# A change to a kernel

A Trainium2 kernel in raw Bass. Each change is traced through the code before it is run; then its result is given, and at the end why.

## The inputs

From the reference program:

~~~python
D_MODEL = 1024
BATCH = 1
SEQ = 512
DEPTH = 2
N_MIXERS = 2
QK_DIM = 64
V_DIM = 2 * QK_DIM
N_HEADS = D_MODEL // V_DIM
ROPE_DIM = QK_DIM // 4
ROPE_THETA = 500000.0
Q_BLOCK = 128
POOL_WINDOWS = (2, 4, 8, 16)
N_POOL_GROUPS = len(POOL_WINDOWS)
POOL_GROUP = D_MODEL // N_POOL_GROUPS
D_FF = 4 * D_MODEL
EPS = 1e-6
LAMBDA_STD = 0.1
kernel_name = "hybrid_diffattn_multiscale_pool_encoder"
_drawn_inputs = setup_inputs
def setup_inputs(seed: int = 0) -> dict:
    key = jax.random.key(seed)
    ks = jax.random.split(key, 20)
    n_attn = (DEPTH + N_MIXERS - 1) // N_MIXERS
    n_pool = DEPTH // N_MIXERS
    f32 = jnp.float32
    nrm = lambda k, shape, s: jax.random.normal(k, shape, f32) * s
    x = jax.random.normal(ks[0], (BATCH, SEQ, D_MODEL), f32)
    offsets = jax.random.randint(ks[1], (BATCH, 1), 0, 4096, dtype=jnp.int32)
    positions = (offsets + jnp.arange(SEQ, dtype=jnp.int32)[None, :]).astype(jnp.int32)
    return {
        "x": x,
        "positions": positions,
        "norm_mix": 1.0 + nrm(ks[2], (DEPTH, D_MODEL), 0.05),
        "norm_mlp": 1.0 + nrm(ks[3], (DEPTH, D_MODEL), 0.05),
        "attn_w_qkv": nrm(ks[4], (n_attn, D_MODEL, 3 * D_MODEL), D_MODEL ** -0.5),
        "attn_w_o": nrm(ks[5], (n_attn, N_HEADS * V_DIM, D_MODEL), (N_HEADS * V_DIM) ** -0.5),
        "attn_q_gain": 1.0 + nrm(ks[6], (n_attn, QK_DIM), 0.05),
        "attn_k_gain": 1.0 + nrm(ks[7], (n_attn, QK_DIM), 0.05),
        "attn_lam_q1": nrm(ks[8], (n_attn, QK_DIM), LAMBDA_STD),
        "attn_lam_k1": nrm(ks[9], (n_attn, QK_DIM), LAMBDA_STD),
        "attn_lam_q2": nrm(ks[10], (n_attn, QK_DIM), LAMBDA_STD),
        "attn_lam_k2": nrm(ks[11], (n_attn, QK_DIM), LAMBDA_STD),
        "attn_sub_gain": 1.0 + nrm(ks[12], (n_attn, V_DIM), 0.05),
        "pool_w": nrm(ks[13], (n_pool, N_POOL_GROUPS, POOL_GROUP, POOL_GROUP), POOL_GROUP ** -0.5),
        "pool_scale": 0.5 + nrm(ks[14], (n_pool, D_MODEL), 0.05),
        "mlp_w1": nrm(ks[15], (DEPTH, D_MODEL, D_FF), D_MODEL ** -0.5),
        "mlp_w2": nrm(ks[16], (DEPTH, D_FF, D_MODEL), D_FF ** -0.5),
    }
def setup_inputs(seed=0):
    import zlib
    import numpy as np
    out = dict(_drawn_inputs(seed))
    spreads = {}
    factors = {'attn_lam_k1': 8.0, 'attn_lam_q2': 8.0}
    for name, (base, spread) in spreads.items():
        noise = np.random.default_rng([zlib.crc32(name.encode()), seed]).standard_normal(out[name].shape)
        drawn = base * np.exp(spread * noise) if base else spread * noise
        out[name] = __import__('jax').numpy.asarray(drawn.astype(out[name].dtype))
    for name, factor in factors.items():
        out[name] = (out[name] * factor).astype(out[name].dtype)
    return out
~~~

## The kernel

This version passes the check below. Parts that the changes do not touch are left out, as marked.

~~~python
import math
from contextlib import ExitStack
import numpy as np
import concourse.bass as bass
from concourse import mybir
F32 = mybir.dt.float32
F32R = mybir.dt.float32r
I32 = mybir.dt.int32
ALU = mybir.AluOpType
ACT = mybir.ActivationFunctionType
AX = mybir.AxisListType
P = 128
D = 1024
S = 512
DFF = 4096
QK = 64
VD = 128
NH = D // VD
ROPE = QK // 4
# ... lines 20 to 26 left out
NT = S // P
BANK = 512
SLAB = 8 * BANK
PIECE = SLAB // 4
# ... lines 31 to 34 left out
PAD = max(WINDOWS) // 2
BW = P + 2 * PAD
STEPS = NH * NT
PROJ = ((0, 0), (1, 0), (2, 0), (0, 1), (1, 1), (2, 1))
AHEAD = 3
SUMMED = (8, 5, 7)
# ... lines 41 to 48 stand in the diff
    ((29, (0, 1, 2)), (30, (3,))),
    ((30, (0, 1)), (31, (2,)), (33, (3,))),
    ((31, (0, 1, 2)), (32, (3,)), (33, (4,))))
# ... lines 52 to 60 left out
FILL = filler_steps()
# ... lines 62 to 64 left out
LAST = STEPS + 6
MAP_BANKS = 2
def side_turns():
    seq = [(-1, "q", 0), (-1, "k", 0)]
    for i in range(1, LAST):
        h, phase = divmod(i, NT)
        if phase == 1 and h + 1 < NH:
            seq.append((i, "q", h + 1))
        if phase == 2 and h + 1 < NH:
            seq.append((i, "k", h + 1))
# ... lines 75 to 80 stand in the diff
WO0 = 6
MLP0 = WO0 + 2
H_AT = (0, 2, 1, 3, 4, 5, 6, 7)
POOLS = MLP0 + NB
MLP1 = POOLS + 1
HALF_T = S // 2
# ... lines 87 to 89 left out
NP = len(PRODUCTS)
P1, P7, P6, P5, P2, P3, P4 = range(NP)
PRODUCT_BANK = (4, 6, 0, 2, 4, 6, 2)
# ... lines 93 to 105 left out
NU = len(UNITS)
# ... lines 107 to 126 left out
def build_trunk(nc, x, positions, norm_mix, norm_mlp, w_qkv, w_o, q_gain, k_gain, lam_q1, lam_k1,
                lam_q2, lam_k2, sub_gain, pool_w, pool_scale, w1, w2, out):
    ctx = ExitStack()
    with ctx:
# ... lines 131 to 146 left out
        def inside(base, *wanted):
            made = []
            for name, shape, dt in wanted:
                made.append(at(name, shape, dt, base))
                base += size(shape)
            return made
        def sem(name):
            return ctx.enter_context(nc.semaphore(name))
# ... lines 155 to 163 left out
        scratch = region(34)
# ... lines 165 to 179 left out
        acc = inside(v_region, *[(f"acc{i}", [P, 2, BANK], F32) for i in range(NP)])
        late = v_region + NP * 4 * 1024
        t_shape = [P, 2, BANK]
        lt1, lt2, lt4, r_bc, band_hi, band_lo, band_f, inv_cnt = inside(
            late, ("lt1", t_shape, F32), ("lt2", t_shape, F32), ("lt4", t_shape, F32), ("r_bc", [P, S], F32),
            ("band_hi", [P, NG, 3, BW], F32R), ("band_lo", [P, NG, 2, BW], F32R), ("band_f", [P, 3, BW], F32),
            ("inv_cnt", [P, S], F32))
        lt1_lo, lt2_lo, lt4_lo = inside(late, *[(f"{n}_lo", t_shape, F32R) for n in ("lt1", "lt2", "lt4")])
        nsum, nsq, diag = inside(v_region + P7 * 4 * 1024, ("nsum", [P, S], F32), ("nsq", [P, 4, S], F32),
                                 ("diag", [P, S], F32))
        lb = inside(w_at[3], *[(f"lb{n}", t_shape, F32) for n in PIECES])
        lb_lo = inside(w_at[3], *[(f"lb{n}_lo", t_shape, F32R) for n in PIECES])
        b_hi = inside(w_at[1], *[(f"b_hi{k}", t_shape, F32R) for k in range(4)])
        w2_raw = dict(zip(PIECES, lb)) | {T3: lb[1], T1: lt1, T2: lt2, T4: lt4}
        w2_lo = dict(zip(PIECES, lb_lo)) | {T3: lb_lo[1], T1: lt1_lo, T2: lt2_lo, T4: lt4_lo}
        early, later = slice(0, HALF_T), slice(HALF_T, S)
        u_part = {A11: u_raw[:, 0:2, early], "A21": u_raw[:, 0:2, later], A12: u_raw[:, 2:4, early],
                  A22: u_raw[:, 2:4, later]} | {n: s_raw[:, k, :, :] for k, n in enumerate(S_ORDER)}
        u_part_hi = {A11: u_hi[:, 0:2, early], S3: u_hi[:, 0:2, later], A12: u_hi[:, 2:4, early],
# ... lines 199 to 208 stand in the diff
        x_sq, lam_in, lam_t, ropet, in_rows, pos_rows, posi = inside(
            scratch, ("x_sq", [P, NT, D], F32),
            ("lam_in", [P, 4, QK], F32), ("lam_t", [P, 2, QK], F32), ("ropet", [P, 16, NT * HALF], F32),
            ("in_rows", [P, P], F32), ("pos_rows", [P, P], F32), ("posi", [P, P], I32))
        qs0, qs1, qs2, qs3, qsq0, qsq1, rt0, rt1 = inside(
            x_region, *[(f"qs{k}", [P, S], F32) for k in range(4)], ("qsq0", [P, S], F32), ("qsq1", [P, S], F32),
            ("rt0", [P, 2 * NT, ROPE], F32), ("rt1", [P, 2 * NT, ROPE], F32))
        qs, qsq, rt = [qs0, qs1, qs2, qs3], [qsq0, qsq1], [rt0, rt1]
        (val1,) = inside(x_region, ("val1", [P, 2, NT, BANK], F32R))
        val = [val0, val1]
        ident = sb("ident", [P, P])
# ... lines 220 to 250 left out
        pair = [ctx.enter_context(nc.psum_tensor(f"pair{k}", [P, 2, BANK], F32)) for k in range(2)]
        bank = [pair[k // 2][:, k % 2, :] for k in range(4)]
        bank += [ctx.enter_context(nc.psum_tensor(f"bank{k}", [P, BANK], F32)) for k in range(4, 8)]
# ... lines 254 to 302 left out
        turn_lo_done = sem("turn_lo_done")
        side_turned = sem("side_turned")
# ... lines 305 to 311 stand in the diff
        wo_ready = sem("wo_ready")
        wo_added = sem("wo_added")
# ... lines 314 to 366 left out
        def reach(t):
            b0, b1 = max(t * P - PAD, 0), min(t * P + P + PAD, S)
            c0 = b0 - (t * P - PAD)
# ... lines 370 to 376 stand in the diff
        def turn_bank(what, n):
            return bank[2 + n % 2] if what == "map" else bank[4]
        def turn_scale(what):
            if what == "map":
                return 1.0
            if what == "o":
                return sub_col[:, 0:1]
            return qk_col[:, 0:1] if what == "q" else qk_col[:, 1:2]
# ... lines 385 to 392 left out
        def w1_piece(b, k):
            layer, j = divmod(b, NB)
# ... lines 395 to 402 left out
        def _(sp):
# ... lines 404 to 407 left out
            def load(slab, k, src, width=PIECE):
# ... lines 409 to 412 left out
                sp.dma_start(dst, src).then_inc(raw_loaded[k], 16)
# ... lines 414 to 453 left out
            ov = out.rearrange("a (t p) d -> p (a t) d", p=P)
            for n, (t, nh) in enumerate(UNITS[:-1]):
                sp.wait_ge(y_added, y_at(2 * NB - 1) + n + 1)
                sp.dma_start(ov[:, t, nh * BANK:(nh + 1) * BANK], sum_part((t, nh))).then_inc(stored[n % 4], 16)
            t, nh = UNITS[-1]
            for k in range(2):
                sp.wait_ge(y_added, y_at(2 * NB - 1) + NU + k)
                half = slice(k * BANK // 2, (k + 1) * BANK // 2)
# ... lines 462 to 466 left out
        def _(pool):
# ... lines 468 to 484 left out
            T = [ropet[:, n, :] for n in range(16)]
            ang, whole, rem, low, turns_, part, cnt = T[4], T[5], T[6], T[7], T[8], T[9], T[10]
# ... lines 487 to 549 left out
            def qk_square(n):
# ... lines 551 to 553 left out
                g.tensor_tensor(qsq[n % 2][:], qs[n % 4][:], qs[n % 4][:], ALU.mult).then_inc(qk_squared, 1)
            def qk_root(n):
# ... lines 556 to 559 left out
                if n >= 2 * NT:
                    link(root)
                    half, which, t = n // 8, n // 4 % 2, n % 4
                    r = qk_r[:, n % 2, :].rearrange("p (h m) -> p h m", m=2).unsqueeze(3).to_broadcast([P, 4, 2, QK])
                    dst = qkn[:, 4 * half:4 * half + 4, which, t, :].rearrange("p h (m d) -> p h m d", m=2)
                    root = g.tensor_tensor(dst, qs[n % 4][:].rearrange("p (h m d) -> p h m d", h=4, m=2), r, ALU.mult)
                root.then_inc(qk_r_done, 1)
            qk_square(0)
            for n in range(1, 2 * NT):
                qk_square(n)
# ... lines 570 to 586 stand in the diff
                    if X_ADDED[c] == i:
                        pool.wait_ge(y_kept, c + 1)
                        pool.wait_ge(x_summed, c + 1)
                        g.tensor_tensor(y_part[:, c, :], y_part[:, c, :], x_kept[:, c, :], ALU.add).then_inc(x_added, 1)
                    if X_SUMMED[c] == i:
                        pool.wait_ge(proj_done, NT * WO0)
                        g.tensor_tensor(x_kept[:, c, :], f32(hT_hi[:, c, :]), f32(hT_lo[:, c, :]), ALU.add)\
# ... lines 594 to 600 left out
            def norm_sums(m):
                for c in range(SUMMED[m]):
# ... lines 603 to 610 left out
                    g.tensor_tensor(nsum[:], first_sum, nsq[:, c % 4, :], ALU.add).then_inc(n_summed, 1)
# ... lines 612 to 634 left out
            def band(gi):
# ... lines 636 to 646 left out
                for t in [*range(hw), *range(S - hw + 1, S)]:
                    cnt = min(t + hw, S) - max(t - hw, 0)
                    tile, col = band_tile(t // P), t % P + PAD
# ... lines 650 to 653 left out
                for t in (0, 1, NT - 1):
                    b0, b1, cols = reach(t)
# ... lines 656 to 684 left out
        def _(act):
# ... lines 686 to 688 left out
            def split_hi(s, k, slot):
                act.wait_ge(raw_loaded[k], s * 16 + 16)
                wait_used(act, s - 2)
                if s >= WO0:
                    a.activation(w_hi[slot][:, k * PIECE:(k + 1) * PIECE], raw[k][:], ACT.Copy).then_inc(w_hi_done, 1)
                    return
                for c in range(2):
                    cols = slice(c * BANK, (c + 1) * BANK)
# ... lines 697 to 699 left out
            def w1_hi(b, k):
# ... lines 701 to 705 left out
                a.activation(w_hi[0][:, k * PIECE:(k + 1) * PIECE], raw[k][:], ACT.Copy).then_inc(w_hi_done, 1)
            def pool_w_hi(k):
                act.wait_ge(raw_loaded[k], POOLS * 16 + 16)
                act.wait_ge(y_ready, y_at(NB - 1))
                a.activation(pw_hi[:, k, :], raw[k][:, 0:2 * GW], ACT.Copy).then_inc(w_hi_done, 1)
            def w2_hi(b, n):
# ... lines 712 to 724 left out
                a.activation(b_hi[home][:], w2_raw[n][:], ACT.Copy).then_inc(w2_hi_done, 1)
            def h_hi(n):
                t, half = n // 2, n % 2
# ... lines 728 to 748 left out
            def qk_copy(n, src, tile):
# ... lines 750 to 754 left out
                a.activation(qs[n % 4][:], src[:], ACT.Copy, scale=in_r[:, n % NT:n % NT + 1]).then_inc(qk_copied, 1)
            def v_hi_part(half, t, src, tile):
                act.wait_ge(proj_done, tile + 1)
                if half:
                    act.wait_ge(qk_ready, 4 * NT)
                a.activation(val[half][:, 0, t, :], src[:], ACT.Copy, scale=in_r[:, t:t + 1]).then_inc(v_hi_done, 1)
            def keep_turn(what, n):
# ... lines 762 to 769 stand in the diff
                if what in "qk" and n >= 2:
                    act.wait_ge(scored, NT * (n - 1))
                a.activation(hi, turn_bank(what, n)[:], ACT.Copy, scale=turn_scale(what)).then_inc(side_kept, 1)
# ... lines 773 to 785 left out
            for s in range(AHEAD):
                for t in range(NT):
# ... lines 788 to 802 left out
                    else:
                        v_hi_part(0, t, bank[tile % 4], tile)
                        if t == 1:
                            act.wait_ge(cols_ready, 1)
                            keep_turn("q", 0)
                        if t == 2:
                            keep_turn("k", 0)
# ... lines 810 to 812 left out
            def exps(i):
# ... lines 814 to 819 left out
                                 accum_out=lsum[:, i, m:m + 1]).then_inc(exp_done, 1)
                act.wait_ge(exp_done, 2 * i + 1)
# ... lines 822 to 828 stand in the diff
                        act.wait_ge(x_summed, c + 1)
                        act.wait_ge(wo_ready, c + 1)
                        a.activation(y_part[:, c, :], bank[6 + f % 2][:], ACT.Copy).then_inc(y_kept, 1)
                if 2 <= i < STEPS + 2:
# ... lines 833 to 840 stand in the diff
                    elif TAKE[f] == i:
                        v_hi_part(1, f - F_V, bank[6 + f % 2], NT * AHEAD + f)
# ... lines 843 to 852 left out
            def norm_hi(m, c):
                norm_ready(m, c)
                a.activation(hT_hi[:, c, :], xT[:, c, :], ACT.Copy, scale=gcol[:, m, c:c + 1]).then_inc(n_hi, 1)
            def norm_square(m, c):
# ... lines 857 to 861 left out
                a.activation(nsq[:, c % 4, :], xT[:, c, :], ACT.Square).then_inc(n_squared, 1)
            for c in range(NC):
                norm_tile(0, c)
            def spread_copy(m):
                act.wait_ge(n_spread, m + 1)
                a.activation(r_bc[:], bank[(6 + 4 * m) % 8][:], ACT.Copy).then_inc(n_rbc, 1)
            def square(b, f):
                act.wait_ge(z_done, b * CH + f + 1)
                a.activation(u_raw[:, f, :], u_raw[:, f, :], ACT.Square).then_inc(u_done, 1)
            def part_hi(b, n):
# ... lines 872 to 875 left out
                a.activation(u_part_hi[n], u_part[n], ACT.Copy).then_inc(u_hi_done, 1)
            def norm_diag(layer):
                act.wait_ge(n_r, 2 * layer + 1)
                for t in range(NT):
                    a.activation(diag[:, t * P:(t + 1) * P], ident[:], ACT.Copy, scale=st_r[:, t:t + 1]).then_inc(n_diag, 1)
# ... lines 881 to 924 left out
            def plain_up(b):
# ... lines 926 to 932 left out
                for f in range(CH):
                    square(b, f)
                    act.wait_ge(u_done, b * CH + f + 1)
                    a.activation(u_hi[:, f, :], u_raw[:, f, :], ACT.Copy).then_inc(u_hi_done, 1)
# ... lines 937 to 950 left out
            def pool_hi(gi):
# ... lines 952 to 954 left out
                for t in range(NT):
                    a.activation(zn_hi[:, gi % 2, t, :],
                                 bank[(2 * gi + t // 2 + 4) % 8][:, t % 2 * GW:(t % 2 + 1) * GW],
                                 ACT.Copy, scale=st_r[:, t:t + 1]).then_inc(zn_hi_done, 1)
# ... lines 959 to 974 left out
        def _(dve):
# ... lines 976 to 982 left out
            def h_lo(n):
                t, half = n // 2, n % 2
# ... lines 985 to 988 left out
            def split_lo(s, k, slot):
                dve.wait_ge(w_hi_done, s * 4 + (k + 1))
                if s >= WO0:
                    cols = slice(k * PIECE, (k + 1) * PIECE)
# ... lines 993 to 995 left out
                for c in range(2):
                    cols = slice(k * PIECE + c * BANK, k * PIECE + (c + 1) * BANK)
# ... lines 998 to 1019 left out
            def input_squares(t):
                dve.wait_ge(x_loaded[t], 16)
                v.tensor_tensor_reduce(out=x_sq[:, t, :], in0=x_nat[:, t, :], in1=x_nat[:, t, :], scale=1.0, scalar=0.0,
                                       op0=ALU.mult, op1=ALU.add, accum_out=in_ss[:, t:t + 1]).then_inc(sq_done, 1)
# ... lines 1024 to 1040 left out
            v.tensor_scalar(in_v[:], in_ss[:], 1.0 / D, EPS, ALU.mult, ALU.add).then_inc(v_done, 1)
# ... lines 1042 to 1056 left out
            def qk_norm(n):
                half, which, t = n // 8, n // 4 % 2, n % 4
                dve.wait_ge(qk_r_done, n + 1)
                full, turn = [P, 4, 2, QK], [P, 4, 2, ROPE]
# ... lines 1061 to 1074 left out
            def v_lo_part(half, t, src):
                dve.wait_ge(v_hi_done, NT * half + t + 1)
# ... lines 1077 to 1079 left out
            def turn_lo(what, n):
                hi, lo = turn_dst(what, n)
                src = turn_bank(what, n)[:]
                if what == "map":
                    dve.wait_ge(turn_kept, n + 1)
                    v.tensor_tensor(lo, src, f32(hi), ALU.subtract).then_inc(turn_lo_done, 1)
                    return
                dve.wait_ge(side_kept, SIDE_NO[what, n] + 1)
                v.scalar_tensor_tensor(lo, src, turn_scale(what), f32(hi), ALU.mult, ALU.subtract)\
                    .then_inc(side_lo_done, 1)
# ... lines 1090 to 1097 left out
            for s in range(AHEAD):
                for t in range(NT):
# ... lines 1100 to 1111 left out
                    if n == 2 * NT:
                        turn_lo("q", 0)
                    if n == 2 * NT + 2:
                        turn_lo("k", 0)
                if s == 1:
                    finish_columns()
            def maxima(i):
                dve.wait_ge(scored, i + 1)
                if i >= 2:
# ... lines 1121 to 1134 stand in the diff
            def mix_factor(i):
                dve.wait_ge(mix_rooted, i + 1)
                dve.wait_ge(l0_scaled, i + 1)
                v.tensor_tensor(mixc[:, i % 2, :], l0n[:, i % 2, :], rl1[:, i % 2:i % 2 + 1], ALU.mult)\
                    .then_inc(mix_known, 1)
            def combine(i):
                q = i % 2
                dve.wait_ge(mix_known, i + 1)
# ... lines 1143 to 1167 stand in the diff
                    link(v.tensor_reduce(o_ss[:], osq[:].rearrange("p (t d) -> p t d", t=NT), AX.X, ALU.add))
# ... lines 1169 to 1174 stand in the diff
                    if TAKE[f] + 2 == i:
                        qk_norm(2 * NT + f)
                for s, steps in SPLIT.items():
# ... lines 1178 to 1180 left out
            def add_wo(c):
                dve.wait_ge(wo_ready, NC + c + 1)
                dve.wait_ge(x_added, c + 1)
                v.tensor_tensor(xT[:, c, :], y_part[:, c, :], bank[c][:], ALU.add).then_inc(wo_added, 1)
            def norm_lo(m, c):
# ... lines 1186 to 1192 stand in the diff
                    norm_lo(0, c - 1)
            norm_lo(0, NC - 1)
            def norm_v(m):
                dve.wait_ge(n_stat, NT * (m + 1))
                v.tensor_scalar(st_v[:, 0:NT], bank[(7 + 4 * ((m + 1) // 2)) % 8][:, 0:NT], 1.0 / D, EPS, ALU.mult, ALU.add)\
                    .then_inc(n_v, 1)
            def hidden(b, f):
                dve.wait_ge(h1_ready, b * CH + f + 1)
                v.scalar_tensor_tensor(u_raw[:, f, :], up_bank(b, f)[:], 0.0, r_bc[:], ALU.max, ALU.mult)\
                    .then_inc(z_done, 1)
            def part_sum(b, n):
# ... lines 1204 to 1207 left out
                elif n == S1:
                    dve.wait_ge(u_done, CH * b + CH)
                    one, two, op = "A21", A22, ALU.add
# ... lines 1211 to 1222 left out
            def gather(b, idx, tt):
                done = 2 * idx + tt + 1
                dve.wait_ge(y_ready, y_at(b) + done)
                src = bank[(PRODUCT_BANK[idx] + tt + 4 * (b // NB)) % 8][:]
# ... lines 1227 to 1319 left out
            def finish_unit(b, n):
# ... lines 1321 to 1324 left out
                v.tensor_tensor(dst, dst, bank[(4 + n % 4 + 4 * (b // NB)) % 8][:], ALU.add).then_inc(y_added, 1)
            def add_turned(c):
                dve.wait_ge(xt_turned, c + 1)
                v.tensor_tensor(xT[:, c, :], xT[:, c, :], bank[c % 4][:], ALU.add).then_inc(xt_added, 1)
            def add_old(n):
                dve.wait_ge(xo_turned, n + 1)
                dst = sum_part(UNITS[n])
                v.tensor_tensor(dst, dst, bank[4 + n % 4][:], ALU.add).then_inc(xo_added, 1)
# ... lines 1333 to 1368 left out
            def rest_of_sum():
                for k, c in enumerate((6, 7)):
# ... lines 1371 to 1373 left out
                    v.tensor_tensor(nsq[:, 1, :], nsq[:, 1, :], nsq[:, c % 4, :], ALU.add).then_inc(pool_rest, 1)
                dve.wait_ge(n_summed, ADDED[2])
                dve.wait_ge(pool_rest, 2)
                v.tensor_tensor(nsum[:], nsum[:], nsq[:, 1, :], ALU.add).then_inc(pool_total, 1)
# ... lines 1378 to 1380 left out
            def pool_lo(gi):
                for t in range(NT):
# ... lines 1383 to 1385 left out
                    v.scalar_tensor_tensor(zn_lo[:, gi % 2, t, :],
                                           bank[(2 * gi + t // 2 + 4) % 8][:, t % 2 * GW:(t % 2 + 1) * GW],
                                           st_r[:, t:t + 1], f32(zn_hi[:, gi % 2, t, :]),
                                           ALU.mult, ALU.subtract).then_inc(zn_lo_done, 1)
            def pool_add(c):
                dve.wait_ge(pooled, c + 1)
                v.scalar_tensor_tensor(xT[:, c, :], bank[(c + 4) % 8][:], gcol[:, 3, c:c + 1], xT[:, c, :],
                                       ALU.mult, ALU.add).then_inc(pool_added, 1)
# ... lines 1394 to 1428 left out
            for k, half in enumerate((slice(0, BANK // 2), slice(BANK // 2, BANK))):
# ... lines 1430 to 1432 left out
                src = bank[(4 + (NU - 1 - 3 * k) % 4 + 4 * (b // NB)) % 8]
                v.tensor_tensor(dst, dst, src[:, half], ALU.add).then_inc(y_added, 1)
        @block.tensor
        def _(pe):
            def mm(o, lhsT, rhs, start=False, stop=False, **kw):
                return nc.tensor.matmul(o, lhsT, rhs, start=start, stop=stop, **kw)
            def three(o, lh, ll, rh, rl_, start, stop):
                mm(o, lh, rh, start=start)
                mm(o, lh, rl_)
                return mm(o, ll, rh, stop=stop)
            pe.wait_ge(consts, 3)
            def turn_in(t):
                pe.wait_ge(x_loaded[t], 16)
                for half in range(2):
# ... lines 1447 to 1449 left out
                    for c in range(4):
                        last = nc.tensor.transpose(bank[4 + n % 4][:, c * P:(c + 1) * P],
                                                   x_nat[:, t, (4 * half + c) * P:(4 * half + c + 1) * P], ident[:])
                    last.then_inc(x_in_turned, 1)
            def project(tile, dst, pieces=range(4)):
                s, t = divmod(tile, NT)
                hi, lo = w_hi[s % 2], w_lo[s % 2]
                for c in range(2 * pieces[0], 2 * pieces[-1] + 2):
# ... lines 1458 to 1461 left out
                    cols = slice(t * P, (t + 1) * P)
                    last = three(dst[:], hT_hi[:, c, cols], hT_lo[:, c, cols],
# ... lines 1464 to 1467 left out
            def turn(what, n):
                if what == "map":
                    pe.wait_ge(a_done, n + 1)
# ... lines 1471 to 1477 stand in the diff
                    src = [qkn[:, n, which, t, :] for t in range(NT)]
                if what == "map" and n >= MAP_BANKS:
# ... lines 1480 to 1485 stand in the diff
                        pe.wait_ge(h_lo_done, 2 * NT)
# ... lines 1487 to 1492 stand in the diff
            keep_turning(8)
            pe.wait_ge(in_rows_loaded, 16)
            nc.tensor.transpose(bank[1][:, 0:NC], in_rows[0:NC, :], ident[0:NC, 0:NC]).then_inc(in_col_turned, 1)
            turn_in(0)
            pe.wait_ge(pos_rows_ready, 1)
            nc.tensor.transpose(bank[2][:, 0:NT], pos_rows[0:NT, :], ident[0:NT, 0:NT]).then_inc(pos_turned, 1)
# ... lines 1499 to 1502 left out
            for c in range(2):
                mm(bank[0][:], hT_hi[:, c, 0:P], w_hi[0][:, c * BANK:(c + 1) * BANK], start=c == 0)
                mm(bank[0][:], hT_lo[:, c, 0:P], w_hi[0][:, c * BANK:(c + 1) * BANK])
            pe.wait_ge(w_lo_done, 1)
            for c in range(2):
                mm(bank[0][:], hT_hi[:, c, 0:P], w_lo[0][:, c * BANK:(c + 1) * BANK])
# ... lines 1509 to 1513 left out
            for tile in range(NT, NT * AHEAD):
# ... lines 1515 to 1517 left out
                if tile == 2 * NT + 1:
                    turn("q", 0)
                if tile == 2 * NT + 2:
                    turn("k", 0)
            def scores(i):
                h, t = divmod(i, NT)
                hi, lo = qkT_hi[h % 2], qkT_lo[h % 2]
                if t == 0:
                    pe.wait_ge(side_lo_done, SIDE_NO["k", h] + 1)
                if i >= 1:
                    pe.wait_ge(exp_done, 2 * i)
                cols = slice(t * P, (t + 1) * P)
                for n, (lhs, rhs) in enumerate(((hi, hi), (hi, lo), (lo, hi))):
                    for m in range(2):
# ... lines 1532 to 1553 stand in the diff
                if part == 0:
                    g = f - 2
                    if 0 <= g < F_V:
# ... lines 1557 to 1562 left out
                if f < F_Y:
                    project(NT * AHEAD + f, dst, (2 * part, 2 * part + 1))
                else:
                    for k in W_O_PARTS[c][part][1]:
                        pe.wait_ge(w_lo_done, 4 * WO0 + k + 1)
                        pe.wait_ge(side_lo_done, SIDE_NO["o", k] + 1)
# ... lines 1569 to 1571 left out
            def w_o_part(dst, c, k, start, stop):
                slot = (WO0 + k // 4) % 2
                cols = slice(k % 4 * D + c * P, k % 4 * D + (c + 1) * P)
                return three(dst[:], w_hi[slot][:, cols], w_lo[slot][:, cols], oT[k][:, 0, :], oT[k][:, 1, :],
                             start, stop)
            def w_o_rest(cs, ks):
                for c in cs:
                    for k in ks:
                        if c == 0:
                            pe.wait_ge(w_lo_done, 4 * WO0 + k + 1)
                            pe.wait_ge(side_lo_done, SIDE_NO["o", k] + 1)
                        if k >= W_O_DONE[c]:
                            last = w_o_part(bank[c], c, k, k == W_O_DONE[c], k == NH - 1)
                    if ks[-1] == NH - 1:
                        last.then_inc(wo_ready, 1)
            for i in range(LAST):
                if i < 2:
                    pe.wait_ge(v_lo_done, 2 * i + 2)
                now = [part for part, step in FILL.items() if step == i]
                if i < STEPS:
                    scores(i)
                if i == STEPS + 1:
                    pe.wait_ge(exp_done, 2 * STEPS)
                    w_o_rest((0, 1), (4, 5))
                if i == STEPS + 2:
                    pe.wait_ge(turn_lo_done, STEPS)
                    w_o_rest((2, 3), (4, 5))
                if 2 <= i < STEPS + 2:
# ... lines 1600 to 1619 stand in the diff
                return three(up_bank(b, f)[:], w_hi[0][:, cols], w_lo[0][:, cols], hT_hi[:, c, :], hT_lo[:, c, :],
                             c == 0, c == NC - 1)
            def up_last(b, f):
# ... lines 1623 to 1660 left out
            def products(b):
                for idx, (left, right) in enumerate(PRODUCTS):
                    hi, lo = u_part_hi[left], u_part_lo[left]
                    for tt in range(2):
# ... lines 1665 to 1671 left out
                        cols = slice(tt * P, (tt + 1) * P)
# ... lines 1673 to 1676 left out
            def unit(b, n, ks=range(CH)):
# ... lines 1678 to 1681 left out
                cols = slice(t * P, (t + 1) * P)
# ... lines 1683 to 1692 left out
            def last_unit(b):
                n = NU - 1
                t, nh = UNITS[n]
                cols = slice(t * P, (t + 1) * P)
                for unit_of, half in ((n, slice(0, BANK // 2)), (n - 3, slice(BANK // 2, BANK))):
                    dst = bank[(4 + unit_of % 4 + 4 * (b // NB)) % 8]
                    pe.wait_ge(y_added, y_at(b) + (n - 3 if unit_of == n else unit_of + 1))
                    for k in range(CH):
                        piece_of = f"B{k // 2 + 1}{nh + 1}"
                        last = three(dst[:, half], u_hi[:, k, cols], u_lo[:, k, cols],
                                     b_hi[PLAIN_HOME[piece_of]][:, k % 2, half], w2_lo[piece_of][:, k % 2, half],
                                     k == 0, k == CH - 1)
                    last.then_inc(y_ready, 1)
            def first_units(b):
                unit(b, 0, range(3))
# ... lines 1708 to 1714 stand in the diff
            w_o_rest((4,), (4, 5, 6, 7))
            w_o_rest((5, 6, 7), (7,))
            def stat(m, t):
# ... lines 1718 to 1723 left out
                dst, cols = bank[(7 + 4 * ((m + 1) // 2)) % 8][:, t:t + 1], slice(t * P, (t + 1) * P)
                last = mm(dst, nsum[:, cols], ones[:, 0:1], start=True, stop=m < 2)
                for c in range(SUMMED[2], NC) if m == 2 else ():
                    last = mm(dst, nsq[:, c % 4, cols], ones[:, 0:1], stop=c == NC - 1)
                last.then_inc(n_stat, 1)
            def spread(n):
                pe.wait_ge(n_diag, NT * (n + 1))
                mm(bank[(6 + 4 * n) % 8][:], ones[:], diag[:], start=True, stop=True).then_inc(n_spread, 1)
            def turn_unit(n):
                t, nh = UNITS[n]
                pe.wait_ge(y_added, y_at(NB - 1) + n + 1)
                src = sum_part((t, nh))
# ... lines 1736 to 1755 left out
            def pool_map(gi, ts=range(NT)):
                for t in ts:
                    for c in range(2):
# ... lines 1759 to 1762 left out
                        cols = slice(t * P, (t + 1) * P)
# ... lines 1764 to 1769 left out
            def windows(c):
                gi = c // 2
                dst = bank[(c + 4) % 8]
                for t in range(NT):
                    b0, b1, cols = reach(t)
                    zc = slice(c % 2 * P, (c % 2 + 1) * P)
                    mm(dst[:, b0:b1], zn_hi[:, gi % 2, t, zc], band_hi[:, gi, band_tile(t), cols], start=t == 0,
                       skip_group_check=True)
                    if t in (0, NT - 1):
                        mm(dst[:, b0:b1], zn_hi[:, gi % 2, t, zc], band_lo[:, gi, t // (NT - 1), cols],
                           skip_group_check=True)
# ... lines 1781 to 1856 left out
~~~

## The check

Each version is built for the chip and then run in the instruction-level simulator with its race detector on. The run must end, and the outputs must be finite and agree with the reference within bounds. A version can fail by a data race, a semaphore race, a deadlock, NaN or inf, wrong values, a read of memory that it has not written, or a refusal by the build. The simulator fills memory that was never written with NaN and refuses most reads of bytes that still belong to an earlier tile.

## Change 1, to the kernel above

~~~diff
--- before.py
+++ after.py
@@ -41,8 +41,8 @@
 ADDED = (0, 7, 11, 17)
 F_V, F_Y, F_END = 8, 12, 20
 W_O_PARTS = (
-    ((20, (0, 1)), (21, (2, 3))),
-    ((19, (0, 1)), (22, (2, 3))),
+    ((20, (0, 1)), (22, (2, 3))),
+    ((19, (0, 1)), (21, (2,)), (22, (3,))),
     ((23, (0, 1, 2)), (24, (3,))),
     ((25, (0, 1)), (26, (2, 3))),
     ((27, (0, 1)), (28, (2, 3, 4))),
@@ -75,6 +75,7 @@
         if phase == 0 and 0 <= h - 2 < NH:
             seq.append((i, "o", h - 2))
     return seq
+BACK = {NT * h + 7: h for h in range(NH)}
 SIDE = side_turns()
 SIDE_NO = {(what, n): k for k, (_, what, n) in enumerate(SIDE)}
 EXTRA = {step: (what, n) for step, what, n in SIDE if step >= 0}
@@ -199,10 +200,10 @@
                      A22: u_hi[:, 2:4, later], S1: s_hi[:, 0, :, :], S2: s_hi[:, 1, :, :], S4: s_hi[:, 2, :, :]}
         u_part_lo = {A11: a11_lo[:], A12: u_lo[:, 2:4, early], A22: u_lo[:, 2:4, later]}
         u_part_lo |= {n: s_lo[:, k, :, :] for k, n in enumerate(S_ORDER)}
-        aT_hi, aT_lo, p0, p1, oc, osq, qkT1_hi, qkT1_lo = inside(
-            scratch, ("aT_hi", [P, 2, S], F32R), ("aT_lo", [P, 2, S], F32R),
+        aT_hi, aT_lo, p0, p1, oc, ov, osq, qkT1_hi, qkT1_lo = inside(
+            scratch, ("aT_hi", [P, 3, S], F32R), ("aT_lo", [P, 3, S], F32R),
             ("p0", [P, 2, S], F32), ("p1", [P, 2, S], F32),
-            ("oc", [P, 2, S], F32), ("osq", [P, S], F32),
+            ("oc", [P, S], F32), ("ov", [P, S], F32), ("osq", [P, S], F32),
             ("qkT1_hi", [P, 2, S], F32R), ("qkT1_lo", [P, 2, S], F32R))
         qkT_hi, qkT_lo = [qkT0[0], qkT1_hi], [qkT0[1], qkT1_lo]
         probs = [p0, p1]
@@ -305,7 +306,9 @@
         side_kept = sem("side_kept")
         side_lo_done = sem("side_lo_done")
         pv_done = sem("pv_done")
-        o_kept = sem("o_kept")
+        ov_kept = sem("ov_kept")
+        back_turned = sem("back_turned")
+        back_kept = sem("back_kept")
         o_squared = sem("o_squared")
         o_v_done = sem("o_v_done")
         o_normed = sem("o_normed")
@@ -370,7 +373,7 @@
             return b0, b1, slice(c0, c0 + b1 - b0)
         def turn_dst(what, n):
             if what == "map":
-                return aT_hi[:, n % 2, :], aT_lo[:, n % 2, :]
+                return aT_hi[:, n % 3, :], aT_lo[:, n % 3, :]
             if what == "o":
                 return oT[n][:, 0, :], oT[n][:, 1, :]
             return qkT_hi[n % 2][:, "qk".index(what), :], qkT_lo[n % 2][:, "qk".index(what), :]
@@ -570,17 +573,11 @@
                 qk_root(n - 1)
             qk_root(2 * NT - 1)
             for i in range(LAST + 1):
-                if i >= 7 and (i - 7) % NT == 0:
-                    h = (i - 7) // NT
-                    pool.wait_ge(o_kept, 2 * h + 2)
-                    if h:
-                        pool.wait_ge(o_v_done, h)
-                    g.tensor_tensor(osq[:], oc[:, h % 2, :], oc[:, h % 2, :], ALU.mult).then_inc(o_squared, 1)
                 if i >= 8 and (i - 8) % NT == 0:
                     h = (i - 8) // NT
                     pool.wait_ge(o_v_done, h + 1)
                     link(g.tensor_tensor(o_r[:], o_v[:], minus_half[:, 0:NT], ALU.pow))
-                    o_tile = oc[:, h % 2, :].rearrange("p (t d) -> p t d", t=NT)
+                    o_tile = oc[:].rearrange("p (t d) -> p t d", t=NT)
                     g.tensor_tensor(o_tile, o_tile, o_r[:].unsqueeze(2).to_broadcast([P, NT, VD]), ALU.mult)\
                         .then_inc(o_normed, 1)
                 for c in range(NC):
@@ -762,8 +759,8 @@
                 hi, _ = turn_dst(what, n)
                 if what == "map":
                     act.wait_ge(turned, n + 1)
-                    if n >= 2:
-                        act.wait_ge(pv_done, n - 1)
+                    if n >= 3:
+                        act.wait_ge(pv_done, (n - 3) // 2 + 1)
                     a.activation(hi, turn_bank(what, n)[:], ACT.Copy).then_inc(turn_kept, 1)
                     return
                 act.wait_ge(side_turned, SIDE_NO[what, n] + 1)
@@ -822,7 +819,23 @@
                 if i >= 2:
                     act.wait_ge(mix_known, i - 1)
                 a.activation(l0n[:, i % 2, :], lsum[:, i, 0:1], ACT.Copy, scale=neg_lam[:, 0:1]).then_inc(l0_scaled, 1)
+            def keep_values(h):
+                act.wait_ge(pv_done, 2 * h + 2)
+                if h:
+                    act.wait_ge(back_turned, h)
+                a.activation(ov[:], bank[5][:], ACT.Copy).then_inc(ov_kept, 1)
+            def keep_back(h):
+                act.wait_ge(back_turned, h + 1)
+                if h:
+                    act.wait_ge(side_turned, SIDE_NO["o", h - 1] + 1)
+                    act.wait_ge(o_v_done, h)
+                a.activation(oc[:], bank[4][:], ACT.Copy).then_inc(back_kept, 1)
+                a.activation(osq[:], bank[4][:], ACT.Square).then_inc(o_squared, 1)
             for i in range(LAST + 1):
+                if i in BACK:
+                    keep_values(BACK[i])
+                if EXTRA.get(i - 1, "q")[0] == "o":
+                    keep_turn(*EXTRA[i - 1])
                 for f in range(F_Y, F_END):
                     if TAKE[f] == i:
                         c = f - F_Y
@@ -833,8 +846,10 @@
                     keep_turn("map", i - 2)
                 if i < STEPS:
                     exps(i)
-                if i in EXTRA:
+                if i in EXTRA and EXTRA[i][0] != "o":
                     keep_turn(*EXTRA[i])
+                if i in BACK:
+                    keep_back(BACK[i])
                 for f in range(F_Y):
                     if TAKE[f] == i and f < F_V:
                         qk_copy(2 * NT + f, bank[6 + f % 2], NT * AHEAD + f)
@@ -1121,14 +1136,6 @@
                     dve.wait_ge(exp_done, 2 * (i - 1))
                 for m in range(2):
                     v.tensor_reduce(nmax[:, i % 2, m:m + 1], bank[m][:], AX.X, ALU.max, negate=True).then_inc(max_done, 1)
-            def o_keep(n):
-                h, pair = divmod(n, 2)
-                dve.wait_ge(pv_done, 2 * n + 2)
-                if h >= 2 and pair == 0:
-                    dve.wait_ge(side_turned, SIDE_NO["o", h - 2] + 1)
-                v.tensor_reduce(oc[:, h % 2, 2 * pair * VD:(2 * pair + 2) * VD].rearrange("p (t d) -> p t d", t=2),
-                                bank[5][:].rearrange("p (t m d) -> p t d m", t=2, m=2), AX.X, ALU.add)\
-                    .then_inc(o_kept, 1)
             def mix_root(i):
                 dve.wait_ge(exp_done, 2 * i + 2)
                 v.reciprocal(rl1[:, i % 2:i % 2 + 1], lsum[:, i, 1:2]).then_inc(mix_rooted, 1)
@@ -1143,25 +1150,19 @@
                 v.scalar_tensor_tensor(probs[q][:, 0, :], probs[q][:, 1, :], mixc[:, q, :], probs[q][:, 0, :],
                                        ALU.mult, ALU.add).then_inc(a_done, 1)
             for i in range(LAST + 1):
-                if i - 1 in EXTRA:
+                if EXTRA.get(i - 1, "o")[0] != "o":
                     turn_lo(*EXTRA[i - 1])
                 for f in range(F_V, F_Y):
                     if TAKE[f] + 1 == i:
                         v_lo_part(1, f - F_V, bank[6 + f % 2])
-                if i >= 5 and i % 2 and (i - 5) // 2 < 2 * NH:
-                    o_keep((i - 5) // 2)
                 if 1 <= i <= STEPS:
                     mix_root(i - 1)
                 if i < STEPS:
                     maxima(i)
-                if 1 <= i <= STEPS:
-                    mix_factor(i - 1)
-                if 2 <= i < STEPS + 2:
-                    turn_lo("map", i - 2)
-                if 1 <= i <= STEPS:
-                    combine(i - 1)
-                if i >= 7 and (i - 7) % NT == 0:
-                    h = (i - 7) // NT
+                if EXTRA.get(i - 1, "q")[0] == "o":
+                    turn_lo(*EXTRA[i - 1])
+                if i >= 8 and (i - 8) % NT == 0:
+                    h = (i - 8) // NT
                     mine = lsum[:, NT * h:NT * h + NT, 0]
                     v.scalar_tensor_tensor(o_sq[:], mine, EPS, mine, ALU.mult, ALU.mult)
                     dve.wait_ge(o_squared, h + 1)
@@ -1169,6 +1170,12 @@
                     if h:
                         dve.wait_ge(o_normed, h)
                     v.scalar_tensor_tensor(o_v[:], o_ss[:], 1.0 / VD, o_sq[:], ALU.mult, ALU.add).then_inc(o_v_done, 1)
+                if 1 <= i <= STEPS:
+                    mix_factor(i - 1)
+                if 2 <= i < STEPS + 2:
+                    turn_lo("map", i - 2)
+                if 1 <= i <= STEPS:
+                    combine(i - 1)
                 for f in range(F_V):
                     if TAKE[f] + 1 == i:
                         qk_sum(2 * NT + f)
@@ -1186,7 +1193,7 @@
                 dve.wait_ge(n_hi, NC * m + c + 1)
                 v.scalar_tensor_tensor(hT_lo[:, c, :], xT[:, c, :], gcol[:, m, c:c + 1], f32(hT_hi[:, c, :]),
                                        ALU.mult, ALU.subtract).then_inc(n_lo, 1)
-            dve.wait_ge(pv_done, STEPS)
+            dve.wait_ge(pv_done, 2 * NH)
             for c in range(NC):
                 add_wo(c)
                 if c:
@@ -1471,7 +1478,7 @@
                     src = [probs[n % 2][:, 0, t * P:(t + 1) * P] for t in range(NT)]
                 elif what == "o":
                     pe.wait_ge(o_normed, n + 1)
-                    src = [oc[:, n % 2, t * P:(t + 1) * P] for t in range(NT)]
+                    src = [oc[:, t * P:(t + 1) * P] for t in range(NT)]
                 else:
                     which = "qk".index(what)
                     pe.wait_ge(qk_ready, 2 * NT * (n // (NH // 2)) + NT * which + NT)
@@ -1480,6 +1487,10 @@
                     pe.wait_ge(turn_lo_done, n - MAP_BANKS + 1)
                 if what != "map":
                     k = SIDE_NO[what, n]
+                    if what == "o":
+                        pe.wait_ge(o_squared, n + 1)
+                    if what == "q" and n >= 3:
+                        pe.wait_ge(o_squared, n - 2)
                     if k:
                         pe.wait_ge(side_lo_done, k)
                     else:
@@ -1487,6 +1498,17 @@
                 for t in range(NT):
                     last = nc.tensor.transpose(turn_bank(what, n)[:, t * P:(t + 1) * P], src[t], ident[:])
                 last.then_inc(turned if what == "map" else side_turned, 1)
+            def turn_back(h):
+                pe.wait_ge(ov_kept, h + 1)
+                pe.wait_ge(side_lo_done, max(SIDE_NO[turn] for turn in SIDE_NO if turn in (("k", h + 2), ("o", h - 1),
+                                                                                     ("k", NH - 1))) + 1
+                           if h < NH - 2 else SIDE_NO["o", h - 1] + 1)
+                for t in range(NT):
+                    n = NT * h + t
+                    first_slot = min(n % 3, (n ^ 1) % 3)
+                    col = (t // 2 * 2 + (n % 3 != first_slot)) * P
+                    last = nc.tensor.transpose(bank[4][:, t * P:(t + 1) * P], ov[:, col:col + P], ident[:])
+                last.then_inc(back_turned, 1)
             def keep_turning(n):
                 for _ in range(n):
                     nc.tensor.transpose(bank[0][:, 0:P], ident[:], ident[:])
@@ -1532,22 +1554,22 @@
                         rows = slice(m * QK, (m + 1) * QK)
                         last = mm(bank[m][:], lhs[rows, 0, cols], rhs[rows, 1, :], start=n == 0, stop=n == 2)
                 last.then_inc(scored, 1)
-            def values(i):
-                h, t = divmod(i, NT)
+            def values(p):
+                h, late = divmod(p, 2)
                 half = h // (NH // 2)
-                pe.wait_ge(turn_lo_done, i + 1)
-                if t == 0:
+                pe.wait_ge(turn_lo_done, 2 * p + 2)
+                if not late:
                     pe.wait_ge(v_lo_done, NT * (half + 1))
-                if t % 2 == 0 and i:
-                    pe.wait_ge(o_kept, i // 2)
+                    if h:
+                        pe.wait_ge(ov_kept, h)
                 cols = slice(h % 4 * VD, (h % 4 + 1) * VD)
-                main = t % 2 * 2 * VD
+                dst = bank[5][:, late * 2 * P:(late + 1) * 2 * P]
+                s0, s1 = sorted((2 * p % 3, (2 * p + 1) % 3))
                 for k in range(NT):
                     keys = slice(k * P, (k + 1) * P)
-                    mm(bank[5][:, main:main + 2 * VD], aT_hi[:, i % 2, keys], val[half][:, :, k, cols],
-                       start=k == 0, skip_group_check=True)
-                    last = mm(bank[5][:, main:main + VD], aT_lo[:, i % 2, keys], val[half][:, 0, k, cols],
-                              stop=k == NT - 1, skip_group_check=True)
+                    v_hi, v_lo = (val[half][:, part, k, cols] for part in range(2))
+                    last = three(dst, v_hi, v_lo, aT_hi[:, s0:s1 + 1:s1 - s0, keys], aT_lo[:, s0:s1 + 1:s1 - s0, keys],
+                                 k == 0, k == NT - 1)
                 last.then_inc(pv_done, 1)
             def filler(f, part):
                 dst = bank[6 + f % 2]
@@ -1600,20 +1622,25 @@
                     turn("map", i - 2)
                 for part in now[:1]:
                     filler(*part)
-                values_first = not now and 3 <= i < STEPS
-                if values_first:
-                    values(i - 3)
-                if i in EXTRA and i < STEPS:
+                values_first = not now and i < STEPS
+                valued = i % 2 == 0 and 4 <= i < STEPS + 4
+                if valued and values_first:
+                    values(i // 2 - 2)
+                if i in EXTRA and EXTRA[i][0] != "o":
                     turn(*EXTRA[i])
-                if 3 <= i < STEPS + 3 and not values_first:
-                    values(i - 3)
+                if i == STEPS + 3:
+                    w_o_rest((0, 1), (6,))
+                if i in BACK:
+                    turn_back(BACK[i])
+                if valued and not values_first:
+                    values(i // 2 - 2)
                 for part in now[1:]:
                     filler(*part)
                 if i == STEPS + 3:
-                    w_o_rest(range(4), (6,))
+                    w_o_rest((2, 3), (6,))
                     pe.wait_ge(y_kept, NC)
                     w_o_rest((6, 7), (4, 5, 6))
-                if i in EXTRA and i >= STEPS:
+                if i in EXTRA and EXTRA[i][0] == "o":
                     turn(*EXTRA[i])
             def up_part(b, f, c):
                 cols = slice(c * FB + f * P, c * FB + (f + 1) * P)
@@ -1708,7 +1735,7 @@
                 unit(b, 1, range(3))
                 unit(b, 0, (3,))
                 unit(b, 1, (3,))
-            pe.wait_ge(o_kept, 2 * NH)
+            pe.wait_ge(ov_kept, NH)
             w_o_rest((5,), (4, 5, 6))
             w_o_rest(range(4), (7,))
             pe.wait_ge(side_lo_done, len(SIDE))
~~~

### Trace

1. The hunks in order.
 - `W_O_PARTS`: filler steps of two entries move.
 - `BACK`: new map from step 4h+7 to h.
 - Scratch: `aT_hi` and `aT_lo` go from 2 to 3 slots, `oc` shrinks to [P, S], `ov` is new.
 - Semaphores: `o_kept` goes; `ov_kept`, `back_turned`, `back_kept` come.
 - `turn_dst`: map slot becomes n % 3.
 - Pool: the `osq` product goes; `oc` loses its slot index.
 - Act: the map reuse wait changes; `keep_values` and `keep_back` are new; "o" keeps move one step later.
 - Vector: `o_keep` goes; the "o" `turn_lo` and the `o_v` block move; the final wait becomes `pv_done` 2 * NH.
 - Tensor: "o" reads `oc`; extra `o_squared` waits; `turn_back` on bank 4; `values(p)` over pairs in bank 5; the step loop is reordered; the late wait becomes `ov_kept` NH.

2. Scratch space. Old: 4+4+4+4+4+2+4+4 = 30 KiB. New: 6+6+4+4+2+2+2+4+4 = 34 KiB against `region(34)`, exactly full if the unit is KiB. `p1` now lies at 16 to 20 KiB, over `lam_in`, `lam_t` and most of `ropet`. Its first write is in `exps(1)`, after the normalised and turned q and k and, by the printed `cols_ready` wait, after the columns. The lines computing lambda and the rope tables are left out, so only that much can be said. The name `ov` also occurs inside the `sp` function, where it is a local assignment, so nothing clashes.

3. Map slots. Is a slot overwritten while `values` still reads it? Map n is kept at step n+2, after `act.wait_ge(pv_done, (n - 3) // 2 + 1)`. For n=3 the wait is 1, and `values(0)` runs at step 4. For n=5 it is 2, and `values(1)` runs at step 6, needing `turn_lo_done` 4, which maps 0 to 3 give. For n=31 it is 15, and `values(14)` runs at step 32. The low halves follow `turn_kept`, so they inherit the wait. The reuse is closed.

4. `values(p)`. Pair (2,3) has slots 2 and 0, so the slice is 0:3:2; pair (4,5) has 1 and 2, slice 1:3:1. Each is a step in a free dimension, legal for a moving operand. The destination is 256 columns of bank 5. The `start` of the late half clears only written-bits, not data, as the Trainium skill's PSUM page states, and the early group has already stopped. Operands are [key, d] and [key, query], so the result is [d, query], and `turn_back` restores [query, d]. Its columns for h=0: n=0 gives 0, n=1 gives 1, n=2 gives 3, n=3 gives 2, matching the sorted slots.

5. Bank 5 reuse. An even p with h ≥ 1 waits `ov_kept` h, which comes after `keep_values(h-1)` has copied the bank. `keep_values` waits `pv_done` 2h+2 and `back_turned` h. No overlap is left.

6. `back_kept` is incremented and never awaited. Does anything read `oc` before its copy ends? The pool waits `o_v_done`, which follows `o_squared`, and the Square is issued after the Copy on the ScalarE queue, which the Trainium skill calls strict FIFO. The passing vector block relies on the same arrangement for `o_sq` ahead of a linked reduce. This suspicion does not yield a fault.

7. Side order. `SIDE` is built in step order: q0=0, k0=1, q1=2 (step 1), k1=3 (step 2), q2=4 (step 5), k2=5 (step 6), o0=6 (step 8), q3=7, k3=8, o1=9, q4=10, k4=11, o2=12, q5=13, k5=14, o3=15, q6=16, k6=17, o4=18, q7=19, k7=20 (step 26). Tensor, act and vector each handle at most one per step in that order, so the counters agree with `SIDE_NO`. The default arguments `"q"` and `"o"` in `EXTRA.get` index to a letter and select nothing extra.

8. `turn_back(0)` at PE step 7. The lines are `pe.wait_ge(ov_kept, h + 1)` and then `pe.wait_ge(side_lo_done, max(SIDE_NO[turn] for turn in SIDE_NO if turn in (("k", h + 2), ("o", h - 1), ("k", NH - 1))) + 1 if h < NH - 2 else ...)`. What value is awaited? With h=0 the tuple is ("k",2), ("o",-1), ("k",7). ("o",-1) is no key. ("k",2) has number 5, and ("k",7) is a key too, number 20. The maximum is 20, so the wait is for 21. Python binds `+ 1` before the conditional, and 0 < 6, so this branch is taken.

9. Can `side_lo_done` reach 21 by then? Its visible increments come from `turn_lo` for side turns, one each, after `side_kept`, which follows `side_turned`, which PE increments in `turn`. Before step 7 PE has issued q0, k0, q1, k1, q2, k2: at most 6 increments. o0 comes at step 8 and k7 at step 26, both behind this wait in PE's own stream. The count stays at 6 while PE waits for 21. No other engine turns anything into bank 4.

10. Do other engines reach this point without a block? `keep_values(0)` needs `pv_done` 2: `values(0)` runs at step 4 and `values(1)` at step 6, both issued before `turn_back(0)`. So `ov_kept` becomes 1 and PE passes the first wait, then stands on the second. Act next stands in `keep_back(0)` on `back_turned` 1, and vector stands soon after on `o_squared` or a further score. A middle trip, h=3, would also ask for 21 at step 19; only h ≥ 6 uses the other branch: h=6 asks o5+1, h=7 asks o6+1. The intended bound for h=0 is evidently 6, but the code takes the largest of the three.

11. Remaining places. "o" turns wait `o_squared` n+1, protecting bank 4 from the act reads. `keep_back(h)` waits the "o" turn of h-1 and `o_v_done` h before rewriting `oc` and `osq`. The filler hunk still gives each chunk it changes the pieces 0 to 3 in order. No further fault appears there.

12. Weighing. The printed lines show no certain race or refusal ahead of step 7; the `p1` overlay is an early new exposure, and the order of the tables before the scores covers it as far as shown. The `side_lo_done` wait at 21 is unreachable on every schedule, since the turn that must supply it follows it on the same engine. The forecast is a run that stops at `turn_back(0)`.

Verdict before the run: it deadlocks (chance of passing: 3 in 100).

### Result

The version deadlocked.

~~~text
DeadlockException: Deadlock detected!
simulate(): machine quiescent with 15 timeline(s) still parked — deadlock:
  Core 0: PE waits for DVE, DVE waits for PE.
  Core 0: PE is stuck at I-6313 (Matmult, kernel.py:1510): side_lo_done (Sem161) is 6 and must be >= 21. DVE I-3447 (TensorScalarPtr, kernel.py:1103) would add 1, but comes 17 instructions after I-3420, where DVE is stuck; 17 more instructions would add to it.
  Core 0: DVE is stuck at I-3420 (EventSemaphore, just before kernel.py:1138): scored (Sem149) is 8 and must be >= 9. PE I-6324 (Matmult, kernel.py:1445) would add 1, but comes 10 instructions after I-6313, where PE is stuck; 23 more instructions would add to it.
  Core 0: ACT is stuck at I-1563 (Activation, kernel.py:832): back_turned (Sem164) is 0 and must be >= 1. PE I-6316 (Matmult, kernel.py:1510) would add 1, but comes 3 instructions after I-6313, wher
~~~

## Trying a fix

Steps 8 and 9 found this fault. The message shows it on PE: `side_lo_done` is 6 and must be 21, because `("k", NH - 1)` enters the maximum. A repair must await only the last turn already issued, `("k", h + 2)`, which asks 6 at h=0.

~~~diff
--- before.py
+++ after.py
@@ -1501,7 +1501,5 @@
             def turn_back(h):
                 pe.wait_ge(ov_kept, h + 1)
-                pe.wait_ge(side_lo_done, max(SIDE_NO[turn] for turn in SIDE_NO if turn in (("k", h + 2), ("o", h - 1),
-                                                                                     ("k", NH - 1))) + 1
-                           if h < NH - 2 else SIDE_NO["o", h - 1] + 1)
+                pe.wait_ge(side_lo_done, SIDE_NO["k", h + 2] + 1 if h < NH - 2 else SIDE_NO["o", h - 1] + 1)
                 for t in range(NT):
                     n = NT * h + t
~~~

At step 4h+7 the latest side turn is k(h+2) from step 4h+6, or o(h-1) for h of 6 and 7. Its low half ends the last read of bank 4, so the new wait is reachable and still guards the bank. Everything after step 7 now runs for the first time: the moved fillers, whose takes are partly left out, the three map slots and the late bank reuse. Recounting shows no cycle, so passing is likelier than not. Chance of passing: 80 in 100.

The patched version passed the check.

The run confirms that the wait in `turn_back` was the fault and that the reachable count still guards bank 4; the patched version was not run on a chip. The patch cures the fault and gives up no part of the change. The forecast lists "the three map slots" among what first runs after step 7. In fact map 3 already overwrote slot 0 at step 5, ahead of the stall. No hunk was tested alone.

## Why change 1 failed

The rule comes from the code: an engine must not wait for a semaphore value whose increments depend on its own later instructions. Before the change only side turns wrote bank 4 in the step loop, and each waited there in `turn` for `side_lo_done` at its own number `k`, which turns already issued supply. A chip would be harmed too (not run there): the Trainium skill's hang page lists unsatisfiable semaphore waits as a cause of hangs.

The trace in hindsight. The forecast was right, by the real cause. Steps 8 and 9 decided it, and they hold. Step 10 left open where the vector engine would stop; the message settles it as `scored`, in `maxima(8)`. Recounted, one clause is false: step 7 says act handles at most one side turn per step, but `keep_turn(*EXTRA[i - 1])` for "o" and `keep_turn(*EXTRA[i])` for "q" fall in the same act step, as o0 and q3 do in step 9. The "o" keep comes first there, so the order still agrees with `SIDE_NO` and the verdict is not touched. Step 2 rested on left-out lines for the lambda and rope tables; the patched version keeps the same scratch layout and ran clean in the simulator. The line that sets `HALF` is also left out; if it is `ROPE // 2`, `p1` covers all of `ropet` and `in_rows` too, not just most of `ropet`, which does not touch the verdict. Step 6's unawaited `back_kept` also stands in that version, with the same result.

To carry over. When a wait's target is computed from a table of event numbers, evaluate it for each trip, the first one included, and check that every increment it needs can happen without the waiting engine's own later instructions; a `max` over several keys can select an event far ahead.
